# A change to a kernel

A Trainium2 kernel in raw Bass. Each change is traced through the code before it is run; then its result is given, and at the end why.

## The inputs

From the reference program:

~~~python
D_MODEL = 1024
BATCH = 1
SEQ = 512
DEPTH = 1
GRID_W = 64
CTX_LEN = 256
EPS = 1e-6
N_MOD = 6
HG_HEADS = 8
HG_DK = 128
HG_DV = 128
HG_WIDTH = HG_HEADS * HG_DK
HG_CHUNK = 32
CONV_WIDTH = D_MODEL
CONV_K = 3
N_HEADS = 16
N_KV_HEADS = 4
HEAD_DIM = 64
GQA_GROUP = N_HEADS // N_KV_HEADS
ATTN_WIDTH = N_HEADS * HEAD_DIM
KV_WIDTH = N_KV_HEADS * HEAD_DIM
Q_BLOCK = 128
ROPE_THETA = 10000.0
ATTN_SCALE = HEAD_DIM ** -0.5
N_BRANCHES = 3
IN_SPLITS = (HG_WIDTH,) * 5 + (CONV_WIDTH,) * 3 + (ATTN_WIDTH, KV_WIDTH, KV_WIDTH) + (D_MODEL,) * N_BRANCHES
IN_WIDTH = 5 * HG_WIDTH + 3 * CONV_WIDTH + ATTN_WIDTH + 2 * KV_WIDTH + N_BRANCHES * D_MODEL
N_EXPERTS = 16
EXPERT_FF = 1024
CAPACITY_FACTOR = 2
CHUNK = 64
MIX_WIDTH = D_MODEL
POOL_WIDTH = MIX_WIDTH // 2
POOL_WINDOWS = (2, 4, 8, 16)
POOL_GROUPS = len(POOL_WINDOWS)
POOL_GROUP_DIM = POOL_WIDTH // POOL_GROUPS
DN_WIDTH = MIX_WIDTH - POOL_WIDTH
DN_HEADS = 4
DN_HEAD_DIM = DN_WIDTH // DN_HEADS
CONV_K_2 = 4
def setup_inputs(seed=0):
    out = dict(first_inputs(seed))
    for name, value in second_inputs(seed + 1).items():
        if name != "x":
            out[name + "_2"] = value
    return out
def setup_inputs(seed=0):
    import zlib
    import numpy as np
    out = dict(_drawn_inputs(seed))
    spreads = {}
    factors = {'ctx': 6.029,
     'c_ctx': 2.868,
     'hg_norm_g': 4.095,
     'q_norm_g': 8.0,
     'k_norm_g': 8.0,
     'dt_bias_2': 64.0,
     'dn_out_norm_g_2': 4.206,
     'norm_xattn_g_2': 8.0,
     'mem_norm_g_2': 8.0,
     'a_log_2': 8.0,
     'norm_mlp_g_2': 6.505}
    for name, (base, spread) in spreads.items():
        noise = np.random.default_rng([zlib.crc32(name.encode()), seed]).standard_normal(out[name].shape)
        drawn = base * np.exp(spread * noise) if base else spread * noise
        out[name] = jnp.asarray(drawn.astype(out[name].dtype))
    for name, factor in factors.items():
        out[name] = (out[name] * factor).astype(out[name].dtype)
    return out
~~~

## The kernel

This version passes the check below. Parts that the changes do not touch are left out, as marked.

~~~python
from contextlib import ExitStack
import numpy as np
import concourse.bass as bass
from concourse import mybir
F32 = mybir.dt.float32
I32 = mybir.dt.int32
ALU = mybir.AluOpType
ACT = mybir.ActivationFunctionType
AX = mybir.AxisListType.X
P = 128
D = 1024
KC = D // P
S = 512
C = 256
T = C + S
LT, CT_ = S // P, C // P
NT = T // P
# ... lines 18 to 21 left out
NE, CAP = 16, 64
# ... lines 23 to 83 left out
        self.arena, self.at, self.hi = arena, lo, hi
# ... lines 85 to 94 left out
class WeightStream:
# ... lines 96 to 121 left out
    def load(self, eng, name, then=None, between={}):
        ph = self.phases[name]
        n = len(ph["units"])
        for u, (src, dst, _, _) in enumerate(ph["units"]):
            wait(eng, self.used, ph["first"][u])
            eng.dma_start(dst, src(0)).then_inc(self.full[ph["slots"][u]], 16)
# ... lines 128 to 131 left out
        if ph["iters"] > 1:
            with eng.Fori(1, ph["iters"]) as i:
                for u, (src, dst, _, _) in enumerate(ph["units"]):
                    eng.wait_ge(self.used, i * n + ph["again"][u])
                    eng.dma_start(dst, src(i)).then_inc(self.full[ph["slots"][u]], 16)
# ... lines 137 to 143 left out
def mixed_block_kernel(nc, A, out):
    ctx = ExitStack()
    with ctx:
        sems = {}
        def sem(name):
            if name not in sems:
                sems[name] = ctx.enter_context(nc.semaphore(name))
            return sems[name]
# ... lines 152 to 163 left out
        arena = ctx.enter_context(nc.sbuf_tensor("arena", [P, COLS], F32))
        psum = ctx.enter_context(nc.psum_tensor("psum", [P, 8, BANK], F32))
# ... lines 166 to 170 left out
        ident, ones, ones_half, rot = (const(n) for n in ("ident", "ones", "ones_half", "rot"))
        cos, sin, eps, slots = (const(n) for n in ("cos", "sin", "eps", "slots"))
        masks = const("masks").rearrange("p (l t) -> p l t", l=LEVELS + 1)
        vec1 = fix.take(P)
        vec2 = fix.take(P)
# ... lines 176 to 185 left out
        MIXN, XN, MEMN, MLPN, FIN2, PSC, CONV2 = 0, 8, 16, 24, 32, 40, 44
        SH_A, SC_A, G_A, SH_F, SC_F, G_F = range(6)
        lo = 5230
        XT = Carve(arena, lo, lo + 4096).take(KC, S)
        lo += 4096
        HT_LO = lo
        HT = Carve(arena, lo, lo + 6144).take(KC, T)
        lo += 6144
        BT_LO = lo
# ... lines 195 to 239 left out
        def sp_rows(sp, rows, plan, full):
            r = n = 0
            for name, k in plan:
# ... lines 243 to 249 left out
                if name in ("c_ctx", "final_norm_g", "final_norm_g_2"):
                    src = flat.rearrange("(r n) -> r n", n=P)
                elif name in ("conv_w", "conv_w_2"):
                    src = flat[0].rearrange("t (r n) -> (t r) n", n=P)
                else:
                    src = flat.rearrange("l (r n) -> (l r) n", n=P)
                sp.dma_start(rows[r:r + k, :], src).then_inc(full, 16)
# ... lines 257 to 283 left out
        def pe_setup(pe):
            pe.wait_ge(sem("consts_in"), 16)
            pe.wait_ge(sem("rows1_in"), 16 * N_ROWS1)
            pe.transpose(psum[:, 7, 0:123], rows1[0:123, :], ident[0:123, 0:123]).then_inc(once("rows1_turned"), 1)
# ... lines 288 to 291 left out
            pe.transpose(psum[:, 7, 128:128 + 92], rows2[0:92, :], ident[0:92, 0:92]).then_inc(once("rows_turned"), 1)
# ... lines 293 to 302 left out
        def dve_setup(dve):
# ... lines 304 to 320 left out
            dve.tensor_copy(vec2[:, 0:92], psum[:, 7, 128:128 + 92]).then_inc(sem("vectors"), 1)
            for t in range(2, NT):
                dve_turn_tile(dve, t)
        def act_unit_tile(act, t):
# ... lines 325 to 332 left out
            act.activation(x_unit[:, t, :], token_tile(t), ACT.Identity, scale=root).then_inc(sem("x_unit"), 1)
        def act_setup(act):
# ... lines 335 to 339 left out
            act.activation(c_exp, vec1[:, CVEC:CVEC + 16], ACT.Exp, scale=-1.0).then_inc(once("c_exp"), 1)
# ... lines 341 to 379 left out
        def dve_mod_add(dve, r):
            dve.wait_ge(sem("mod_turned"), r + 1)
            turned = psum[:, 7, :].rearrange("p (c j w) -> p c j w", c=4, j=4)
            bias = vec1[:, ADAB + 16 * r:ADAB + 16 * r + 16].rearrange("p (j c) -> p c j", j=4)
# ... lines 384 to 387 left out
        def dve_mod(dve):
# ... lines 389 to 408 left out
        def norm(src, dst, n, scale, shift, bank, work, ready, folded, squares=None, parts=1):
            NORMS.append(dict(src=src, dst=dst, n=n, scale=scale, shift=shift, bank=bank, work=work, ready=ready,
                              folded=folded, squares=dst if squares is None else squares, parts=parts))
            return len(NORMS) - 1
        def sums_until(m):
            return sum(z["parts"] for z in NORMS[:m])
        def folds(m):
            return sum(z["folded"] for j, z in enumerate(NORMS[:m]) if j != n_mix)
# ... lines 417 to 420 left out
        def act_square_chunk(act, m, k):
            z = NORMS[m]
            act.wait_ge(sem(z["ready"](k)[0]), z["ready"](k)[1])
            act.activation(z["squares"][:, k, :], z["src"][:, k, :], ACT.Square).then_inc(sem("squares"), 1)
        def act_root(act, m, bias=None):
            z = NORMS[m]
            r = z["work"][:, 0:z["n"]]
            act.wait_ge(sem("sums"), sums_until(m) + 1)
            act.activation(r, psum[:, z["bank"], 0:z["n"]], ACT.Ln, bias=eps if bias is None else bias, scale=1.0 / D)
            act.drain()
            act.activation(r, r, ACT.Exp, scale=-0.5).then_inc(sem("roots"), 1)
# ... lines 432 to 435 left out
        def dve_fold(dve, m, k):
            z = NORMS[m]
            dve.wait_ge(sem("squares"), KC * m + k + 1)
            dve.tensor_tensor(z["squares"][:, 0, :], z["squares"][:, 0, :], z["squares"][:, k, :], ALU.add)
            dve.drain()
            if k == KC - 2:
                dve.sem_inc(sem("folded"), 1)
        def pe_norm(pe, m):
            z = NORMS[m]
            chunks = (0, KC - 1) if z["folded"] else range(KC)
            if z["folded"]:
                pe.wait_ge(sem("folded"), folds(m) + 1)
            for k in chunks:
                pe.wait_ge(sem("squares"), KC * m + k + 1)
                mm = pe.matmul(psum[:, z["bank"], 0:z["n"]], ones, z["squares"][:, k, :], start=(k == 0), stop=(k == KC - 1))
            mm.then_inc(sem("sums"), 1)
        def dve_norm(dve, m):
            z = NORMS[m]
            r = z["work"][:, 0:z["n"]]
            dve.wait_ge(sem("roots"), sums_until(m) + 1)
            for k in range(KC):
                ins = dve.scalar_tensor_tensor(z["dst"][:, k, :], z["src"][:, k, :], z["scale"](k), r, ALU.mult, ALU.mult)
                if z["shift"] is None:
                    ins.then_inc(sem("normed"), 1)
# ... lines 460 to 463 left out
        def dve_shift(dve, z, k):
            dve.drain()
            dve.tensor_scalar(z["dst"][:, k, :], z["dst"][:, k, :], z["shift"](k), None, ALU.add).then_inc(sem("normed"), 1)
        def normed(eng, m, k):
            eng.wait_ge(sem("normed"), KC * m + k + 1)
        def dve_first(dve):
# ... lines 470 to 581 left out
        def act_hg_copy(act, i, g):
# ... lines 583 to 585 left out
            if is_first(i) and g == 0:
                act.activation(hq_o[:, 0:S], psum[:, 0, :], ACT.Copy)
                act.activation(hq_o[:, S:2 * S], psum[:, 1, :], ACT.Copy).then_inc(sem("hq_copied"), 1)
            else:
                act.activation(hq_o[:, 0:HALF], psum[:, 0, 0:HALF], ACT.Copy).then_inc(sem("hq_copied"), 1)
        def act_hg_gates(act, i):
            act.wait_ge(sem("head_gates"), i + 1)
            wait(act, sem("head_taken"), i)
            src = psum[:, gates_bank(i), :].rearrange("p (d n) -> p d n", d=2)
            act.activation(hp_f[:, :, 0:C], src, ACT.Sigmoid)
            act.activation(hp_k[:, :, 0:C], src, ACT.Sigmoid, scale=-1.0).then_inc(sem("head_gates_out"), 1)
# ... lines 597 to 607 left out
        def act_hg_forget(act, i):
            act.wait_ge(sem("hq_out"), i * 3 + 3)
            src = hq_o.rearrange("p (d n) -> p d n", d=2)
            act.activation(hp_f[:, :, C:T], src, ACT.Sigmoid)
            act.activation(hp_k[:, :, C:T], src, ACT.Sigmoid, scale=-1.0)
        def act_hg_query(act, i):
            done(act, "hg", i, 7)
            act.activation(hp_q, psum[:, 0, :], ACT.Copy).then_inc(sem("head_query"), 1)
# ... lines 616 to 699 left out
        def act_turn_keys(act, i):
            act.wait_ge(sem("keys_turned"), i)
            for b in range(3):
                m = 4 if b < 2 else 2
                ins = act.activation(hw_kt[:, 4 * b:4 * b + m, :],
                                     psum[:, 4 + b, 0:m * P].rearrange("p (a d) -> p a d", a=m), ACT.Copy)
            ins.then_inc(sem("keys_out"), 1)
# ... lines 707 to 734 left out
        def pe_head_norm(pe, i):
            pe.wait_ge(sem("head_squares"), i)
            pe.matmul(psum[:, 6, :], ones, hw_sq, start=True, stop=True).then_inc(sem("head_mean"), 1)
        def act_head_root(act, i):
# ... lines 739 to 741 left out
            act.activation(hw_r, hw_r, ACT.Exp, scale=-0.5).then_inc(sem("head_root"), 1)
# ... lines 743 to 749 left out
        def pe_hg(pe):
# ... lines 751 to 813 left out
        def dve_hg(dve):
# ... lines 815 to 933 left out
        def act_item_root(act, n):
# ... lines 935 to 939 left out
            act.activation(r, r, ACT.Exp, scale=-0.5).then_inc(sem("item_root"), 1)
# ... lines 941 to 981 left out
        def act_swap(act, n):
# ... lines 983 to 985 left out
            for half in range(2):
                rows = slice(64 * half, 64 * half + 64)
                ins = act.activation(a_k[2 * c + 1 - half][rows, at_:at_ + m], psum[rows, item_bank(n), 0:m], ACT.Copy)
            ins.then_inc(sem("swap_out"), 1)
# ... lines 990 to 1009 left out
        def pe_tail(pe):
# ... lines 1011 to 1057 left out
        def dve_tail(dve):
# ... lines 1059 to 1107 left out
        def turned_copy(eng, s, half):
# ... lines 1109 to 1113 left out
            src = score_banks(half).rearrange("p (a n) -> p a n", a=NT)
            ins = eng.tensor_copy(dst, src) if half else eng.activation(dst, src, ACT.Copy)
            ins.then_inc(sem(f"turned_out_{half}"), 1)
# ... lines 1117 to 1128 left out
        def act_values(act, q):
            act.wait_ge(sem("weighted"), q + 1)
            act.activation(cT[:, q, :], psum[:, values_place(q), :], ACT.Copy).then_inc(sem("attended"), 1)
# ... lines 1132 to 1152 left out
        def pe_gate(pe, q, phase):
            u = unit_of_fill(q, 0)
            wa, wb = gate_weights(q)
            sums = gate_sums(q)
# ... lines 1157 to 1184 left out
        def act_gate_copy(act, q):
# ... lines 1186 to 1188 left out
            act.activation(gate_a, psum[:, 6, 0:HALF], ACT.Copy).then_inc(sem("gate_copied"), 1)
# ... lines 1190 to 1208 left out
        def act_gate(act, q):
# ... lines 1210 to 1215 left out
            act.activation(m, m, ACT.Exp, scale=-1.0).then_inc(sem("gate_out"), 2)
# ... lines 1217 to 1242 left out
        def pe_attn(pe):
# ... lines 1244 to 1276 left out
        def dve_attn(dve):
# ... lines 1278 to 1352 left out
        def pe_merge(pe):
# ... lines 1354 to 1387 left out
        def act_merge(act):
            act_values(act, PAIRS_Q - 1)
            for n, (kind, c) in enumerate(MERGE):
# ... lines 1391 to 1394 left out
                act.activation(mg_a[n % 2], psum[:, 4 * (n % 2), 0:HALF], ACT.Copy).then_inc(sem("merge_copied"), 1)
                if kind == "g":
# ... lines 1397 to 1404 left out
                    act.activation(m, m, ACT.Exp, scale=-1.0).then_inc(sem("gate_out"), 1)
# ... lines 1406 to 1411 left out
        def dve_merge(dve):
# ... lines 1413 to 1455 left out
        def pe_seven(pe, wa, wb, sums, x, t, base, first, last, ready=None):
# ... lines 1457 to 1498 left out
        def act_quad(act, g, base, a):
            if g >= 2:
                act.wait_ge(sem("quad_out"), g - 1)
            act.activation(a, psum[:, base, 0:HALF], ACT.Copy).then_inc(sem("quad_copied"), 1)
        def dve_quad(dve, g, base, a, u, o):
            dve.wait_ge(sem("quad_copied"), g + 1)
            recombine(dve, base, a, u, o)
            dve.sem_inc(sem("quad_out"), 1)
# ... lines 1507 to 1525 left out
        bias = rt.take(NE)
# ... lines 1527 to 1543 left out
        def pe_token_sums(pe):
            z = NORMS[n_ffn]
            pe.wait_ge(sem("folded"), folds(n_ffn) + 1)
            for k in (0, KC - 1):
                pe.wait_ge(sem("squares"), KC * n_ffn + k + 1)
# ... lines 1549 to 1551 left out
            mm.then_inc(sem("sums"), 1)
# ... lines 1553 to 1560 left out
        def pe_router(pe):
# ... lines 1562 to 1587 left out
        def act_token_root(act):
            act.wait_ge(sem("sums"), sums_until(n_ffn) + 1)
            act.activation(r_col, psum[:, 4, 0:LT], ACT.Ln, bias=eps, scale=1.0 / D)
            act.drain()
            act.activation(r_col, r_col, ACT.Exp, scale=-0.5).then_inc(sem("roots"), 1)
        def act_router(act):
            await_once(act, "logits_shifted")
            act.activation(aff, aff, ACT.Exp).then_inc(once("aff_exp"), 1)
            for at_, n in enumerate(HTOK_ORDER):
                act.wait_ge(sem("htok"), at_ + 1)
                act.activation(h2tok[:, n // 2, (n % 2) * 512:(n % 2) * 512 + 512], psum[:, n % 4, :], ACT.Identity,
                               scale=r_col[:, n // 2:n // 2 + 1]).then_inc(sem("htok_out"), 1)
        def dve_router(dve):
            dve.sem_inc(sem("normed"), KC)
# ... lines 1602 to 1612 left out
            dve.wait_ge(sem("roots"), sums_until(n_ffn) + 1)
# ... lines 1614 to 1678 left out
        def act_gather(act, i):
            for half in range(2):
                act.wait_ge(sem("gathered"), 2 * i + half + 1)
                for k in range(4 * half, 4 * half + 4):
                    ins = act.activation(xs[i % 2][:, k, :], psum[:, 6 + half, (k % 4) * P:(k % 4 + 1) * P], ACT.Identity,
                                         scale=scale2[:, k:k + 1], bias=mod[:, SH_F * KC + k, 0:1])
                ins.then_inc(sem("gather_out"), 1)
# ... lines 1686 to 1694 left out
        def act_hot_turn(act, i):
            act.wait_ge(sem("hot_turned"), i + 1)
            act.activation(turned_hot[i % 2], psum[:, 6, :], ACT.Copy).then_inc(sem("hot_out"), 1)
# ... lines 1698 to 1738 left out
        def pe_experts(pe):
# ... lines 1740 to 1781 left out
        def act_experts(act):
            act_gather(act, 0)
            for i in range(PAIRS):
                done(act, "experts", 0, PAIR_UNITS * i + 7)
                act.activation(e_gate, banks(0), ACT.Silu).then_inc(sem("expert_silu"), 1)
                for half in range(2):
                    act.wait_ge(sem("hidden_turned"), 2 * i + half + 1)
                    act.activation(e_hidT[:, 4 * half:4 * half + 4, :], psum[:, half, :].rearrange("p (c t) -> p c t", c=4),
                                   ACT.Copy).then_inc(sem("hidden_out"), 1)
# ... lines 1791 to 1794 left out
                act.activation(ys[i % 2], banks(4), ACT.Copy).then_inc(sem("ys_out"), 1)
        def dve_experts(dve):
# ... lines 1797 to 1812 left out
        X2 = Carve(arena, HT_LO, HT_LO + 4096).take(KC, S)
        after = Carve(arena, HT_LO + 4096, HT_LO + 6144)
# ... lines 1815 to 1828 left out
        def dve_mix_fold(dve, k):
            dve.wait_ge(sem("squares"), KC * n_mix + k + 1)
# ... lines 1831 to 1838 left out
        def pe_mix_norm(pe):
# ... lines 1840 to 1842 left out
            for n in range(KC - FOLDED):
                k = FOLDED + n
                pe.wait_ge(sem("squares"), KC * n_mix + k + 1)
                mm = pe.matmul(psum[:, 4, :], mix_columns[:, n, :], X2[:, k, :], start=False, stop=(k == KC - 1))
            mm.then_inc(sem("sums"), 1)
# ... lines 1848 to 1851 left out
        def dve_fin_fold(dve):
            for k in range(1, KC):
                dve.tensor_tensor(X2[:, 0, :], X2[:, 0, :], X2[:, k, :], ALU.add)
                dve.drain()
            dve.sem_inc(once("fin_folded"), 1)
        def pe_fin_sum(pe, bank):
            await_once(pe, "fin_folded")
            pe.matmul(psum[:, bank, :], ones, X2[:, 0, :], start=True, stop=True).then_inc(once("fin_sum"), 1)
        def act_fin_root(act, bank):
            await_once(act, "fin_sum")
            act.activation(fin_root, psum[:, bank, :], ACT.Ln, bias=eps, scale=1.0 / D)
            act.drain()
            act.activation(fin_root, fin_root, ACT.Exp, scale=-0.5).then_inc(once("fin_root"), 1)
        def dve_fin_scale(dve):
            await_once(dve, "fin_root")
            for k in range(KC):
                dve.scalar_tensor_tensor(X2[:, k, :], XT[:, k, :], fin_weight[:, k:k + 1], fin_root, ALU.mult, ALU.mult)
            dve.drain()
        hm = bT
        n_mix = norm(XT, hm, S, lambda k: mix_gain[:, k:k + 1], None, 4, after.take(S),
                     lambda k: ("scatter_out", KC * (PAIRS - 1) + k + 1), True, X2)
# ... lines 1873 to 1902 left out
        def product(pe, name, i, u, x, bank, n=S, m=None):
            ws.arrived(pe, name, i, u)
            w = ws.dst(name, u)
            for k in range(KC):
                if m is not None:
                    normed(pe, m, k)
# ... lines 1909 to 1911 left out
        def pe_in2(pe):
            pe.wait_ge(sem("gates_in"), 48)
            for k in range(KC):
                normed(pe, n_mix, k)
# ... lines 1916 to 1941 left out
        def pe_rows_spread(pe):
# ... lines 1943 to 1947 left out
            for m, (row, rows) in enumerate(((row_b, slice(0, DNH)), (row_c, GATE))):
                for t in range(LT):
                    mm = pe.transpose(psum[:, 7 - m, t * DNH:(t + 1) * DNH],
                                      row[rows, t * P:(t + 1) * P], ident[rows, rows])
            mm.then_inc(once("columns"), 1)
        def pe_l2_sum(pe, m):
# ... lines 1954 to 1956 left out
            pe.matmul(psum[:, 6 + m % 2, :], ones, l2_sq[m % 2], start=True, stop=True).then_inc(sem("l2_sum"), 1)
# ... lines 1958 to 1962 left out
        def act_in2(act):
# ... lines 1964 to 1967 left out
            act.activation(row_t[GATE, :], psum[GATE, 6, :], ACT.Identity, bias=head_par[GATE, 1:2])
            act.activation(head_par[GATE, 0:1], head_par[GATE, 0:1], ACT.Exp).then_inc(once("dt_added"), 1)
# ... lines 1970 to 1972 left out
            act.activation(row_e[GATE, :], row_e[GATE, :], ACT.Exp, scale=-1.0)
            act.drain()
            act.activation(row_e[GATE, :], row_e[GATE, :], ACT.Ln, bias=ones[GATE, 0:1]).then_inc(once("row_ln"), 1)
            act_fin_root(act, 3)
            await_once(act, "spread")
            act.activation(d_gc.rearrange("p (h t) x -> p h (t x)", h=DNH), psum[:, 2:6, :], ACT.Copy).then_inc(once("spread_copied"), 1)
            await_once(act, "d_factors")
            act.activation(d_f[:, 4, :], gcol, ACT.Exp)
            act.activation(d_f[:, 2, :], d_f[:, 3, :], ACT.Exp)
            act.activation(d_f[:, 1, :], d_f[:, 1, :], ACT.Exp)
# ... lines 1983 to 1985 left out
            act.activation(flat(d_c), flat(d_c), ACT.Exp, scale=-1.0).then_inc(once("decays"), 1)
# ... lines 1987 to 1996 left out
        def act_qkv_copy(act, n):
# ... lines 1998 to 2000 left out
            act.activation(cv_x[n % 2], psum[:, 2 + n % 2, :], ACT.Copy).then_inc(sem("qkv_out"), 1)
# ... lines 2002 to 2006 left out
        def act_l2_root(act, m):
# ... lines 2008 to 2010 left out
            act.activation(l2_rt[m % 2], psum[:, 6 + m % 2, :], ACT.Ln, bias=eps)
            act.drain()
            act.activation(l2_rt[m % 2], l2_rt[m % 2], ACT.Exp, scale=-0.5).then_inc(sem("l2_root"), 1)
        def dve_in2(dve):
# ... lines 2015 to 2030 left out
            for m in range(2):
                ins = dve.tensor_copy(d_cols[:, m].rearrange("p h t -> p t h"),
                                      psum[:, 7 - m, 0:HTN].rearrange("p (t h) -> p t h", t=LT))
            ins.then_inc(once("columns_copied"), 1)
# ... lines 2035 to 2064 left out
        def dve_pool(dve, gi):
# ... lines 2066 to 2070 left out
            src = p_u
            for r in range(gi + 1):
                d = 1 << r
                dst = p_s[r % 2]
                dve.tensor_copy(dst[:, 0:d], src[:, 0:d])
                dve.tensor_tensor(dst[:, d:S], src[:, d:S], src[:, 0:S - d], ALU.add)
                dve.drain()
                src = dst
            dve.tensor_tensor(src, src, counts[:, gi, :], ALU.mult)
            dve.drain()
            dve.tensor_tensor(p_mix[gi], src, p_u, ALU.subtract)
            dve.drain()
            dve.sem_inc(sem("pooled"), 1)
        def dve_conv2nd(dve, n):
            i, u = QKV_ORDER[n // 4][1] // 4, n % 4
            x, y = cv_x[n % 2], qkv[:, 4 * i + u, :]
            taps = vec2[:, CONV2:CONV2 + 48].rearrange("p (t i u) -> p t i u", t=4, i=3)
# ... lines 2088 to 2100 left out
        def scale_pool(dve, g):
            dve.wait_ge(sem("pool_mixed"), g + 1)
            dve.tensor_scalar(ydT[:, g, :], psum[:, 4 + g % 2, :], vec2[:, PSC + g:PSC + g + 1], None, ALU.mult)\
# ... lines 2104 to 2128 left out
        def pe_gram(pe, h, src, bank):
            for t in range(LT):
                c = slice(t * P, (t + 1) * P)
                mm = pe.matmul(psum[:, bank, c], qkv[:, 4 + h, c], qkv[:, src + h, c], start=True, stop=True)
            mm.then_inc(sem("gram"), 1)
        def pe_left(pe, l, h):
# ... lines 2135 to 2145 left out
            for t in range(LT):
                m = h * LT + t
                o = psum[:, 2 + h % 2, t * P:(t + 1) * P]
                if l == 0:
                    mm = pe.transpose(o, d_gc[:, m, :], ident)
# ... lines 2151 to 2164 left out
        TURNS = [(4, 0), (4, 1), (4, 2), (4, 3), (8, 0), (8, 1), (8, 2), (8, 3)]
        def pe_turn_kv(pe, n):
            src, h = TURNS[n]
# ... lines 2168 to 2173 left out
            for t in range(LT):
                c = slice(t * P, (t + 1) * P)
                mm = pe.transpose(psum[:, n % 2, c], qkv[:, src + h, c], ident)
            mm.then_inc(sem("kv_turned"), 1)
        def pe_new_values(pe, t):
            for h in range(DNH):
                m = h * LT + t
                mm = pe.matmul(psum[:, 4 + t % 2, h * P:(h + 1) * P], d_u[:, m, :], d_vb[:, m, :], start=(h == 0), stop=(t == 0),
                               skip_group_check=True)
            return mm
        def pe_dn(pe):
# ... lines 2185 to 2228 left out
            for t in range(LT):
                state = d_s2[(t - 1) % 2]
                if t:
                    pe.wait_ge(sem("dn_state"), t)
                    for h in range(DNH):
                        mm = pe.matmul(psum[:, 4 + t % 2, h * P:(h + 1) * P], d_gc[:, h * LT + t, :], state[:, h, :],
                                       start=False, stop=True, skip_group_check=True)
                    mm.then_inc(sem("new_values"), 1)
                if t:
                    pe.wait_ge(sem("dn_out"), t)
                    for h in range(DNH):
                        pe.matmul(psum[:, 7, h * P:(h + 1) * P], state[:, h, :], qkv[:, h, t * P:(t + 1) * P],
                                  start=(h == 0), stop=False, skip_group_check=True)
# ... lines 2242 to 2247 left out
                for h in range(DNH):
                    mm = pe.matmul(psum[:, 7, h * P:(h + 1) * P], d_vn[t % 2][:, h, :], d_b[:, h * LT + t, :],
                                   start=(t == 0 and h == 0), stop=True, skip_group_check=True)
# ... lines 2251 to 2253 left out
        def act_dn(act):
            act.wait_ge(sem("l2_done"), 8)
            act.activation(l2_all, flat(d_gc), ACT.Exp).then_inc(once("row_exp"), 1)
# ... lines 2257 to 2261 left out
            for l in range(1, LEVELS):
                for h in range(DNH):
                    act.wait_ge(sem("left"), DNH * l + h + 1)
                    act.activation(head(d_y, h), tiles(2 + h % 2), ACT.Copy).then_inc(sem("left_out"), 1)
            for h in range(DNH):
                act.wait_ge(sem("w"), h + 1)
                act.activation(head(d_gc, h), tiles(h), ACT.Copy, scale=-1.0).then_inc(sem("w_out2"), 1)
            act.preload_act_table_set("natural_log_exp_and_others")
            for t in range(LT):
                act.wait_ge(sem("dn_sums"), t + 1)
                o = psum[:, 7, :].rearrange("p (h x) -> p h x", h=DNH)
                act.activation(d_y.rearrange("p (h t) x -> p h t x", h=DNH)[:, :, t, :], o, ACT.Copy)
# ... lines 2274 to 2276 left out
            for h in range(DNH):
                act.wait_ge(sem("dn_mean"), h + 1)
                r = flat(head(d_b, h))
                act.activation(r, psum[:, 4 + h, :], ACT.Ln, bias=eps, scale=1.0 / P)
                act.drain()
                act.activation(r, r, ACT.Exp, scale=-0.5).then_inc(sem("dn_root"), 1)
# ... lines 2283 to 2285 left out
        def dve_inverse(dve, l, h):
            if l == 0:
                dve.wait_ge(sem("left"), h + 1)
                dve.tensor_tensor(head(d_u, h), bmid(ident, LT), tiles(2 + h % 2), ALU.subtract)
# ... lines 2290 to 2298 left out
        def dve_turn_kv(dve, n):
            src, h = TURNS[n]
            hs = slice(h * LT, (h + 1) * LT)
            dve.wait_ge(sem("kv_turned"), n + 1)
            if src == 4:
# ... lines 2304 to 2309 left out
        def dve_dn(dve):
            await_once(dve, "row_exp")
            for h in range(DNH):
# ... lines 2313 to 2317 left out
                dve.tensor_tensor(head(d_t, h), bmid(ident, LT), head(d_gc, h), ALU.subtract)
# ... lines 2319 to 2366 left out
        def add_plain(dve, c, bank):
            return dve.tensor_tensor(X2[:, c, :], bank, X2[:, c, :], ALU.add)
        w_out2 = cut(A["w_out_2"][0], P)
        ws.phase("w_out2nd", 2, [((lambda i, u=u: w_out2[i * 4 + u]),) + unit_place(4 + u) for u in range(4)], [4, 5, 6, 7])
        def dve_wout2(dve):
# ... lines 2372 to 2379 left out
            dve_norm(dve, n_mem)
# ... lines 2381 to 2384 left out
        def pe_wout2(pe):
# ... lines 2386 to 2388 left out
            for u in range(4):
# ... lines 2390 to 2392 left out
                if u == 1:
                    for h in range(DNH):
                        pe.wait_ge(sem("dn_out"), LT)
                        pe.matmul(psum[:, 4 + h, :], ones, flat(head(d_c, h)), start=True, stop=True).then_inc(sem("dn_mean"), 1)
# ... lines 2397 to 2403 left out
            for u in range(4):
                if u == 1:
                    pe_norm(pe, n_mem)
# ... lines 2407 to 2411 left out
        hx = Carve(arena, BT_LO, BT_LO + 4096).take(KC, S)
        spare = Carve(arena, HT_LO + 4096, HT_LO + 6144)
        work2 = spare.take(S)
        work3 = spare.take(S)
        xr = Carve(arena, CT_LO, UNIT_LO)
        mem_tok = xr.take(CT_, D)
# ... lines 2418 to 2421 left out
        x_v = xr.take(CT_, D)
# ... lines 2423 to 2426 left out
        n_mem = norm(mem_raw, memT, C, lambda k: vec2[:, MEMN + k:MEMN + k + 1], None, 5, work3,
                     lambda k: ("mem_out", k + 1), False)
        n_x = norm(X2, hx, S, lambda k: vec2[:, XN + k:XN + k + 1], None, 4, work2,
# ... lines 2430 to 2435 left out
        def pe_mem(pe):
            pe.wait_ge(sem("small_in"), 32)
            for k in range(KC):
                if k >= 2:
                    pe.wait_ge(sem("mem_out"), k - 1)
                for t in range(CT_):
                    mm = pe.transpose(psum[:, 6 + k % 2, t * P:(t + 1) * P], mem_tok[:, t, k * P:(k + 1) * P], ident)
# ... lines 2443 to 2447 left out
        def pe_xproj(pe):
# ... lines 2449 to 2456 left out
            pe_norm(pe, n_x)
# ... lines 2458 to 2469 left out
        def act_xproj(act):
            n = 0
            for name, dst in (("xk", lambda u: x_k[:, u, :]), ("xv", lambda u: x_v[:, :, u * P:(u + 1) * P])):
                for u in range(8):
                    done(act, name, 0, u)
                    src = psum[:, n % 2, 0:C]
                    if name == "xv":
                        src = src.rearrange("p (t n) -> p t n", t=CT_)
                    act.activation(dst(u), src, ACT.Copy).then_inc(sem("xproj_out"), 1)
                    n += 1
                    if n == 8:
                        act_root(act, n_x)
            for j in XQ_JOBS:
                act_job(act, j)
        def dve_norm_x(dve):
            z = NORMS[n_x]
            r = z["work"][:, 0:S]
            dve.wait_ge(sem("roots"), sums_until(n_x) + 1)
            for k in range(KC):
                dve.scalar_tensor_tensor(hx[:, k, :], X2[:, k, :], z["scale"](k), r, ALU.mult, ALU.mult)
                if k % 2:
                    dve.drain()
                    dve_token_sums(dve, hx[:, k - 1:k + 1, :], hx_t[:, k // 2])
            dve.drain()
            dve.sem_inc(sem("normed"), KC)
        def dve_xq(dve):
# ... lines 2496 to 2500 left out
        def pe_xattn(pe):
            for s in range(18):
                if s < 16:
                    j, t = s // 4, s % 4
                    if s == 0:
                        pe.wait_ge(sem("quad_out"), 3)
# ... lines 2507 to 2512 left out
                if s >= 2:
                    r = s - 2
                    if r == 0:
                        pe.wait_ge(sem("quad_out"), 4)
# ... lines 2517 to 2519 left out
                    for m in range(CT_):
                        mm = pe.transpose(psum[:, 4 + r % 2, m * P:(m + 1) * P], x_prob[r % 2][:, m * P:(m + 1) * P], ident)
# ... lines 2522 to 2534 left out
        def act_xattn(act):
            for s in range(18):
                if s < 16:
# ... lines 2538 to 2540 left out
                    act.activation(x_prob[s % 2], psum[:, 2 + s % 2, 0:C], ACT.Exp, bias=x_st[:, s % 2, 1:2], scale=XSCALE,
                                   accum_out=x_st[:, 2 + s % 2, 0:1]).then_inc(sem("exps"), 1)
                if s >= 2:
# ... lines 2544 to 2548 left out
                    act.activation(x_pt[j % 2][:, :, t * P:(t + 1) * P], psum[:, 4 + r % 2, 0:C].rearrange("p (m n) -> p m n", m=CT_),
                                   ACT.Copy).then_inc(sem("turned_out_0"), 1)
# ... lines 2551 to 2553 left out
        def act_xvalues(act, j):
            for c in range(2):
                act.wait_ge(sem("weighted"), PAIRS_Q + 2 * j + c + 1)
                act.activation(xoT[:, 2 * j + c, :], psum[:, 6 + c, :], ACT.Copy).then_inc(sem("attended"), 1)
        def dve_xattn(dve):
# ... lines 2559 to 2578 left out
        def pe_xo(pe):
            for j in XO_JOBS:
                pe_job(pe, j, 4)
        def act_xo(act):
            act.preload_act_table_set("natural_log_exp_and_others")
            for g, j in enumerate(XO_JOBS):
                act_job(act, j)
                act.wait_ge(sem("xo_out"), g + 1)
                for k in (2 * g, 2 * g + 1):
                    act.activation(hx[:, k, :], X2[:, k, :], ACT.Identity, scale=vec2[:, MLPN + k:MLPN + k + 1])\
                       .then_inc(sem("normed"), 1)
                for k in (2 * g, 2 * g + 1):
                    act_square_chunk(act, n_mlp, k)
        def dve_xo(dve):
            for g, j in enumerate(XO_JOBS):
                dve_job(dve, j, xo_o)
                pair = X2[:, 2 * g:2 * g + 2, :].rearrange("p c n -> p (c n)")
# ... lines 2596 to 2600 left out
                normed(dve, n_mlp, 2 * g + 1)
                dve_token_sums(dve, hx[:, 2 * g:2 * g + 2, :], hx_t[:, g])
            dve_job_sums(dve, XO_JOBS[-1] + 2)
            dve_fold(dve, n_mlp, 6)
        n_mlp = norm(X2, hx, S, None, None, 1, work2, lambda k: ("xo_out", k // 2 + 1), True,
                     Carve(arena, CT_LO + 8192, CT_LO + 12288).take(KC, S), 2)
        def pe_mlp_sums(pe, part, base):
            z = NORMS[n_mlp]
            if part == 0:
                pe.wait_ge(sem("folded"), folds(n_mlp) + 1)
                pe.wait_ge(sem("squares"), KC * n_mlp + KC)
            for k in (0, KC - 1):
                mm = pe.matmul(psum[:, base + 1, HALF:S], ones, z["squares"][:, k, HALF * part:HALF * part + HALF],
                               start=False, stop=(k == KC - 1), skip_group_check=True)
            mm.then_inc(sem("sums"), 1)
        def act_mlp_root(act, part, base):
            r = work2[:, HALF * part:HALF * part + HALF]
            act.wait_ge(sem("sums"), sums_until(n_mlp) + part + 1)
            act.activation(r, psum[:, base + 1, HALF:S], ACT.Ln, bias=eps, scale=1.0 / D)
            act.drain()
            act.activation(r, r, ACT.Exp, scale=-1.0).then_inc(sem("roots"), 1)
        FF = 4 * D
        w_up2 = cut(A["w_up_2"][0], P)
        w_dn2 = A["w_down_2"][0].rearrange("(h b k p) (g c n) -> h g b c p k n", h=2, b=2, p=P, c=2, n=P)
        for half in range(2):
# ... lines 2626 to 2632 left out
        hx_t = XT.rearrange("p (q s) (h n) -> p q (s h) n", q=4, h=2)
# ... lines 2634 to 2643 left out
        JOBS = [("xq", g, 0, 2 * g) for g in range(4)] + [("xo", g, 0, 2 * g) for g in range(4)]
        XQ_JOBS, XO_JOBS = range(0, 4), range(4, 8)
        for half in range(2):
            JOBS += [(f"up_{half}", g, 0, 2 * g) for g in range(8)]
            JOBS += [(f"down_{half}", g, b, 4 * g + 2 * b) for g in range(4) for b in range(2)]
        LAST_OF = [j for j, (name, g, b, u) in enumerate(JOBS) if name[:4] != "down" or b == 1]
        def group_of(j):
            return len([i for i in LAST_OF if i < j])
# ... lines 2652 to 2661 left out
        def pe_job(pe, j, tokens):
# ... lines 2663 to 2667 left out
            if b == 0 and n >= 2:
                pe.wait_ge(sem("quad_out"), n - 1)
# ... lines 2670 to 2672 left out
                pe.wait_ge(sem("token_sums"), tokens)
            else:
                x, t = (xoT, xo_t) if name == "xo" else (hx, hx_t)
                if g == 0 and name != "up_1":
                    ready = lambda pe, q: pe.wait_ge(sem("token_sums"), tokens + q + 1)
                if j in (UP_0 + 1, UP_0 + 2):
                    ready = lambda pe, q: pe_mlp_sums(pe, j - UP_0 - 1, 4 * (n % 2)) if q == 3 else None
            pe_seven(pe, *job_weights(j), mlp_sums[j % 2], x, t, 4 * (n % 2), b == 0, j in LAST_OF, ready)\
                .then_inc(sem("weights_used"), 2)
        def act_job(act, j):
            name, g, b, u = JOBS[j]
            n = group_of(j)
            done(act, name, 0, u + 1)
            act_quad(act, n, 4 * (n % 2), quad_a[n >= 8][n % 2])
        def dve_job(dve, j, o):
            n = group_of(j)
            dve_quad(dve, n, 4 * (n % 2), quad_a[n >= 8][n % 2], quad_u[n >= 8], o)
        UP_0 = 8
        def pe_mlp(pe):
            for j in range(UP_0, len(JOBS)):
                name, g, b, u = JOBS[j]
                if j in (UP_0 + 3, UP_0 + 4):
                    pe.wait_ge(sem("roots"), sums_until(n_mlp) + j - UP_0 - 2)
                pe_job(pe, j, 8 if name == "up_0" else 12 + 8 * int(name[-1]) + 4 * b + 4)
        def act_mlp(act):
            for j in LAST_OF:
                name, g, b, u = JOBS[j]
                if j < UP_0:
                    continue
                act_job(act, j)
                if j in (UP_0 + 1, UP_0 + 2):
                    act.wait_ge(sem("quad_out"), group_of(j) + 1)
                    act_mlp_root(act, j - UP_0 - 1, 4 * (group_of(j) % 2))
                if name == "down_1" and g:
                    act_square_chunk(act, n_last, 2 * g - 2)
                    act_square_chunk(act, n_last, 2 * g - 1)
# ... lines 2709 to 2715 stand in the diff
                if name[0] == "u":
                    pair = act2[:, 2 * g:2 * g + 2, :]
                    o = pair.rearrange("p c n -> p (c n)")
                    dve_job(dve, j, o)
                    dve.scalar_tensor_tensor(o, o, 0.0, o, ALU.max, ALU.mult)
                    dve.drain()
                    dve_token_sums(dve, pair, act_t[:, g])
                elif b == 1:
                    dve_job(dve, j, mlp_o)
                    xx = X2[:, 2 * g:2 * g + 2, :]
                    oo = mlp_o.rearrange("p (c n) -> p c n", c=2)
                    if j == UP_0 + 9:
                        dve.wait_ge(sem("roots"), sums_until(n_mlp) + 2)
                    dve.tensor_tensor(oo, oo, bmid(work2, 2), ALU.mult)
                    dve.drain()
# ... lines 2731 to 2765 stand in the diff
                    sp.wait_ge(sem(f"last_out_{half}"), t + 1)
                sp.dma_start(out[0].rearrange("(t p) d -> t p d", p=P)[t], out_tok[:, t, :]).then_inc(sem("stored"), 16)
# ... lines 2768 to 2775 stand in the diff
        SP_STEPS.insert(5, sp_router)
        SP_STEPS.insert(1 + 1 + 1 + list(ws.phases).index('pool2'), sp_small2)
        SP_STEPS.append(sp_last)
        POOL_STEPS = [pool_hg, pool_merge]
        block = ctx.enter_context(nc.Block())
        @block.sync
        def _(sp):
            for step in SP_STEPS:
                step(sp)
        @block.tensor
        def _(pe):
            for step in PE_STEPS:
                step(pe)
        @block.vector
        def _(dve):
            for step in DVE_STEPS:
                step(dve)
        @block.scalar
        def _(act):
            for step in ACT_STEPS:
                step(act)
        @block.gpsimd
        def _(pool):
            for step in POOL_STEPS:
                step(pool)
_INS = ["x", "c", "ctx", "c_ctx", "ada_w", "ada_b", "norm1_g", "norm2_g", "w_in", "hg_lb_logits", "hg_norm_g", "conv_w",
        "q_norm_g", "k_norm_g", "w_proj_a", "w_proj_b", "w_proj_c", "w_out", "router_w", "w_gate", "w_up", "w_down",
        "final_norm_g", "mem_2", "norm_mix_g_2", "w_in_2", "w_pool_2", "pool_scale_2", "conv_w_2", "a_log_2",
        "dt_bias_2", "dn_out_norm_g_2", "w_out_2", "norm_xattn_g_2", "mem_norm_g_2", "w_xq_2", "w_xk_2", "w_xv_2",
        "w_xo_2", "norm_mlp_g_2", "w_up_2", "w_down_2", "final_norm_g_2"]
def kernel(**inputs):
    import concourse.bacc as _bacc
    from concourse.bass_utils import run_bass_kernel_spmd as _run
    nc = _bacc.Bacc("TRN2", target_bir_lowering=False, num_devices=1)
    arrays, args = {}, {}
# ... lines 2811 to 2816 left out
    out = nc.dram_tensor("out", (1, S, D), F32, kind="ExternalOutput").ap()
# ... lines 2818 to 2820 left out
~~~

## The check

Each version is built for the chip and then run in the instruction-level simulator with its race detector on. The run must end, and the outputs must be finite and agree with the reference within bounds. A version can fail by a data race, a semaphore race, a deadlock, NaN or inf, wrong values, a read of memory that it has not written, or a refusal by the build. The simulator fills memory that was never written with NaN and refuses most reads of bytes that still belong to an earlier tile. The race detector takes semaphore waits and drains, with what follows from them, as order. Queue order serves between TensorE's matmuls and transposes, except in the row-tile case below; on another engine it does not order a compute instruction's write after an earlier compute instruction's read, whatever the distance. It also counts as data races, when nothing orders them, two engines on one PSUM bank and 32-partition quadrant, reads included; two matmuls from different row tiles of one tiling mode into one bank and quadrant; and two Pool instructions in which different Q7 cores both read or both write the same 16 partitions, the cores being counted from each operand's start partition. A wait on an engine's compute instruction covers its earlier compute instructions. Most reads of SBUF or PSUM bytes last written under another tensor's name are refused, padding included.

## Change 1, to the kernel above

~~~diff
--- before.py
+++ after.py
@@ -2709,7 +2709,10 @@
         def act_last_root(act):
             act_square_chunk(act, n_last, KC - 2)
             act_square_chunk(act, n_last, KC - 1)
-            act_root(act, n_last)
+            act.wait_ge(sem("sums"), sums_until(n_last) + 1)
+            act.activation(last_r, psum[:, 7, 0:LT], ACT.Ln, bias=eps, scale=1.0 / D)
+            act.drain()
+            act.activation(last_r, last_r, ACT.Exp, scale=-0.5).then_inc(sem("roots"), 1)
         def dve_mlp(dve):
             for j in range(UP_0, len(JOBS)):
                 name, g, b, u = JOBS[j]
@@ -2731,35 +2734,58 @@
                     ins = dve.tensor_tensor(xx, xx, oo, ALU.add)
                     if name == "down_1":
                         ins.then_inc(sem("down_out"), 1)
-                        for k in ((), (1,), (2, 3), (4, 5, 6))[g]:
+                        dve.drain()
+                        for k in (2 * g, 2 * g + 1):
+                            dve.tensor_scalar(XT[:, k, :], X2[:, k, :], vec2[:, FIN2 + k:FIN2 + k + 1], None, ALU.mult)\
+                               .then_inc(sem("normed"), 1)
+                        for k in ((), (1,), (2, 3), (4, 5))[g]:
                             dve_fold(dve, n_last, k)
+                        if g == 3:
+                            dve.sem_inc(sem("folded"), 1)
                     else:
                         dve.drain()
                 if j + 2 < len(JOBS):
                     dve_job_sums(dve, j + 2)
-        n_last = norm(X2, hx, S, lambda k: vec2[:, FIN2 + k:FIN2 + k + 1], None, 2, work2,
-                      lambda k: ("down_out", k // 2 + 1), True)
+        n_last = norm(X2, hx, S, None, None, 7, work3, lambda k: ("down_out", k // 2 + 1), True)
+        last_r = work3[:, 0:LT]
         out_tok = Carve(arena, CT_LO, CT_LO + 4096).take(LT, D)
+        def pe_last_turn(pe, t, half):
+            normed(pe, n_last, 4 * half + 3)
+            for c in range(4):
+                mm = pe.transpose(psum[:, 4 * half + t, c * P:(c + 1) * P], XT[:, 4 * half + c, t * P:(t + 1) * P], ident)
+            mm.then_inc(sem("last_turned"), 1)
+        def pe_last_sums(pe, k):
+            pe.wait_ge(sem("squares"), KC * n_last + k + 1)
+            for t in range(LT):
+                mm = pe.matmul(psum[:, 7, t:t + 1], hx[:, k, t * P:(t + 1) * P], ones[:, 0:1],
+                               start=(k == 0 and t == 0), stop=(k == KC - 1), skip_group_check=True)
+            return mm
         def pe_last(pe):
-            for n in range(8):
-                if n < 2:
-                    normed(pe, n_last, 4 * n + 3)
-                if n >= 4:
-                    pe.wait_ge(sem(f"last_out_{n % 2}"), (n - 2) // 2)
-                for c in range(4):
-                    mm = pe.transpose(psum[:, n % 4, c * P:(c + 1) * P], hx[:, 4 * (n % 2) + c, (n // 2) * P:(n // 2 + 1) * P], ident)
-                mm.then_inc(sem("last_turned"), 1)
-        def last_copy(eng, n):
-            eng.wait_ge(sem("last_turned"), n + 1)
-            dst, src = out_tok[:, n // 2, (n % 2) * 512:(n % 2) * 512 + 512], psum[:, n % 4, :]
-            ins = eng.activation(dst, src, ACT.Copy) if n % 2 else eng.tensor_copy(dst, src)
-            ins.then_inc(sem(f"last_out_{n % 2}"), 1)
+            groups = len(LAST_OF)
+            pe.wait_ge(sem("quad_out"), groups - 1)
+            for t in range(LT):
+                pe_last_turn(pe, t, 0)
+            pe.wait_ge(sem("quad_out"), groups)
+            for t in range(LT - 1):
+                pe_last_turn(pe, t, 1)
+            pe.wait_ge(sem("folded"), folds(n_last) + 1)
+            for k in (0, KC - 2, KC - 1):
+                mm = pe_last_sums(pe, k)
+            mm.then_inc(sem("sums"), 1)
+            pe.wait_ge(sem("roots"), sums_until(n_last) + 1)
+            pe_last_turn(pe, LT - 1, 1)
         def act_last(act):
-            for n in range(1, 8, 2):
-                last_copy(act, n)
+            act.wait_ge(sem("roots"), sums_until(n_last) + 1)
+            for t in range(LT):
+                act.wait_ge(sem("last_turned"), LT + t + 1)
+                act.activation(out_tok[:, t, 512:1024], psum[:, 4 + t, :], ACT.Identity, scale=last_r[:, t:t + 1])\
+                   .then_inc(sem("last_out_1"), 1)
         def dve_last(dve):
-            for n in range(0, 8, 2):
-                last_copy(dve, n)
+            dve.wait_ge(sem("roots"), sums_until(n_last) + 1)
+            for t in range(LT):
+                dve.wait_ge(sem("last_turned"), t + 1)
+                dve.tensor_scalar(out_tok[:, t, 0:512], psum[:, t, :], last_r[:, t:t + 1], None, ALU.mult)\
+                   .then_inc(sem("last_out_0"), 1)
         def sp_last(sp):
             for t in range(LT):
                 for half in range(2):
@@ -2768,8 +2794,8 @@
             sp.wait_ge(sem("stored"), 16 * LT)
         def N(f, m):
             return lambda e: f(e, m)
-        PE_STEPS = [pe_setup, pe_hg, pe_tail, pe_attn, pe_merge, pe_router, pe_experts, pe_mix_norm, pe_in2, pe_dn, pe_wout2, pe_xproj, pe_xattn, pe_xo, pe_mlp, N(pe_norm, n_last), pe_last]
-        DVE_STEPS = [dve_setup, dve_mod, dve_first, dve_hg, dve_tail, dve_attn, dve_merge, dve_router, dve_experts, N(dve_norm, n_mix), dve_in2, dve_dn, dve_wout2, dve_norm_x, dve_xq, dve_xattn, dve_xo, dve_mlp, N(dve_norm, n_last), dve_last]
+        PE_STEPS = [pe_setup, pe_hg, pe_tail, pe_attn, pe_merge, pe_router, pe_experts, pe_mix_norm, pe_in2, pe_dn, pe_wout2, pe_xproj, pe_xattn, pe_xo, pe_mlp, pe_last]
+        DVE_STEPS = [dve_setup, dve_mod, dve_first, dve_hg, dve_tail, dve_attn, dve_merge, dve_router, dve_experts, N(dve_norm, n_mix), dve_in2, dve_dn, dve_wout2, dve_norm_x, dve_xq, dve_xattn, dve_xo, dve_mlp, dve_last]
         ACT_STEPS = [act_setup, act_hg, act_tail, act_attn, act_merge, act_router, act_experts, act_mix_norm, act_in2, act_dn, N(act_norm, n_mem), N(act_squares, n_x), act_xproj, act_xattn, act_xo, act_mlp, act_last_root, act_last]
         BETWEEN = {"mod": {1: sp_setup_late}, "merge": {3: sp_x_again}, "experts": {SLOTS.index(0) - 1: sp_await_w_out}}
         SP_STEPS = [sp_setup] + [lambda e, n=n: ws.load(e, n, sp_mod_late if n == "hg" else None, BETWEEN.get(n, {})) for n in ws.phases]
~~~

### Trace

**Step 1. The hunks, in order.**
- `act_last_root`: the call to `act_root` becomes a Ln/drain/Exp on `last_r` from `psum[:, 7, 0:LT]`. It waits on `sums` and increments `roots`.
- `dve_mlp`: in `down_1`, a drain is added, then two `tensor_scalar` writes of `XT[:, k, :]` that increment `normed`. The folds stop at k=5, and an explicit increment of `folded` comes at g=3.
- `n_last`: scale None, bank 7 instead of 2, work buffer `work3` instead of `work2`. `last_r = work3[:, 0:LT]` is new.
- `pe_last`: transposes now read `XT` into banks 0-3 (half 0) and 4-7 (half 1). `pe_last_sums` writes four columns of bank 7. New waits are on `quad_out`, `folded`, `squares` and `roots`; the waits on `last_out_*` go.
- `act_last` and `dve_last`: scaled evacuations into `out_tok`.
- The step lists drop `pe_norm` and `dve_norm` for `n_last`.

**Step 2. Is the root read in the right layout?** `pe_last_sums` uses `hx[:, k, t*P:(t+1)*P]` as the stationary operand and `ones[:, 0:1]` as the moving one. By the Trainium skill's matmul rule, `lhsT.T @ rhs`, the output is 128 tokens by 1, the channel sum of one chunk. Column t thus holds the sums for tokens 128t to 128t+127, and `last_r[:, t:t+1]` is a per-token column. The transposed output tile has tokens on partitions, so a per-partition scale fits. `scale=1.0 / D`, `bias=eps` and Exp with -0.5 give the same root as `act_root`.

**Step 3. Does the accumulation in bank 7 hold?** The sequence is k=0: t=0 with start, t=1,2,3 without; then k=6 and k=7, none with start. The Trainium skill's PSUM page says that the starting matmul clears the bank's bits, and that a later one without it overwrites where a bit is clear and adds where it is set. Columns 1-3 find clear bits at k=0 and overwrite, then add at 6 and 7. Nothing else starts a group in bank 7 in between: the half-1 turns before the sums reach banks 4, 5 and 6 only.

**Step 4. Are all eight chunks counted?** Folds: g=0 none; g=1 k=1; g=2 k=2,3; g=3 k=4,5. Chunk 0 then holds 0-5. PE adds 0, 6 and 7, which makes eight. `dve_fold` increments `folded` only when `k == KC - 2`, which no longer occurs here, and the explicit `sem_inc` at g=3 replaces it. It follows the drain inside the k=5 fold, so chunk 0 is complete. One increment matches `folds(n_last) + 1`.

**Step 5. Can the folds and squares deadlock?** At g=3, ACT runs `act_job` and then squares 4 and 5, which need `down_out` 3, set at g=2. DVE at g=3 increments `down_out` to 4, writes `XT`, then waits for squares 5 and 6 in count, both from that ACT work. ACT then squares 6 and 7 on `down_out` 4. PE waits for counts +1, +7 and +8. DVE waits on none of the new PE work before `folded`. The chain ends at `sums`, then `roots`, then the last turn.

**Step 6. The `quad_out` counts.** `LAST_OF` has 8 + 2*(8+4) = 32 entries. Group 30 has base 0 and group 31 has base 4. `quad_out` ≥ 31 means DVE has finished group 30, and DVE itself followed ACT's copy through `quad_copied`. Half 0 then writes banks 0-3 while group 31 is read in banks 4-7. `quad_out` ≥ 32 frees banks 4-7. The body of `recombine` is left out; its drain before `sem_inc` cannot be seen, though PE's reuse wait `n - 1` in `pe_job` rests on that same signal.

**Step 7. Is `XT` free when DVE writes it?** `hx_t` is a view of all of `XT`: 4*4*256 = 4096 words. PE reads it through `up_1`. DVE writes `XT` in `down_1` g=0 only after `dve_job`, whose `quad_copied` wait follows ACT's `done`, which follows PE's `weights_used` for that job. A wait covers PE's earlier instructions, so the `up_1` reads are over. DVE's own older writes lie behind many drains. The placement of `act_t` and `act2` is left out; `act_t` is written in `up_1` while `hx_t` is still to be read, so it cannot share `XT`.

**Step 8. Does each XT write read finished X2?** `ins` writes `xx`; the new `dve.drain()` stands before the `tensor_scalar`. The scalar `vec2[:, FIN2 + k:...]` is [P,1] fp32 in SBUF, which VectorE takes. ACT's square of the same X2 chunk is only another read.

**Step 9. `normed` values.** There are 2 increments per g, 8 in all. Half 0 needs +4, reached at g=1; half 1 needs +8, at g=3. Could a wait on `normed` be met by ACT's `n_mlp` increments? ACT's eight are followed by DVE through `normed(dve, n_mlp, 2 * g + 1)`, whose last trip requires all eight, so the two producers are ordered. While PE transposes chunks 0-3, DVE may write chunks 4-7, which are other bytes.

**Step 10. Bank 7 handover.** PE sums, then `sums`; ACT Ln reads bank 7, drains, and Exp increments `roots`; PE waits for `roots` and only then runs `pe_last_turn(pe, 3, 1)` into bank 7. No PE write meets the ACT read. While that turn runs, ACT reads banks 4-6 and DVE reads 0-3.

**Step 11. Evacuation counts.** `last_turned`: half 0 gives 1-4, half 1 t=0..2 gives 5-7, the last gives 8. DVE t waits for t+1; ACT t waits for 5+t. ACT t=3 waits for 8, which PE posts after `roots`, already posted by ACT before `act_last`. `last_out_0` and `last_out_1` each reach 4, matching `t + 1` in `sp_last`. The removed PE waits protected reused banks; now each of eight banks receives one tile.

**Step 12. `work3` and `out_tok`.** `last_r` is written by Ln before any read, under the arena's name. Lines that may reuse `work3` are left out, but the Ln follows `sums`, which follows `folded` (DVE drained), the final squares (ACT) and all earlier PE work, so older users on those three engines are ordered. `out_tok` is written after `roots`, which inherits the same order. Both evacuations read PSUM and write SBUF, legal for VectorE and ScalarE.

**Step 13. Weighing.** Nothing above leads to a failure. The riskiest new access is the last transpose into bank 7, beside ACT's read of the sums; `pe.wait_ge(sem("roots"), sums_until(n_last) + 1)` closes it. The next is the `XT` overwrite, closed by the `quad_copied` wait in `dve_quad`. What remains is unseen placement of the MLP buffers. The forecast is a pass.

Verdict before the run: it passes the check (chance of passing: 88 in 100).

### Result

The version passed the check. It also gave the right result on a Trainium2 chip.

## Why change 1 passed

A near version failed with a data race:

~~~text
RaceCondition: Single-core race (core 0)
READ(arena) without proper synchronization with prior op WRITE(arena) which is Activation instruction #763, but this READ is only synchronized with Activation instructions through #762.
Prior Instruction I-13491 : ACT Activation out=[dt.float32@arena_set+13934:[[53000, 128], [1, 4]]] in=[dt.float32@arena_set+13934:[[53000, 128], [1, 4]], 0, -0.5, 0] func=ActivationFunctionType.Exp  update:S[roots]++1
[cut]
~~~

From that version to this one:

~~~diff
--- before.py
+++ after.py
@@ -2776,4 +2776,5 @@
             pe_last_turn(pe, LT - 1, 1)
         def act_last(act):
+            act.wait_ge(sem("roots"), sums_until(n_last) + 1)
             for t in range(LT):
                 act.wait_ge(sem("last_turned"), LT + t + 1)
~~~

The easiest place to break was ScalarE reading its own result. `act_last_root` ends with `act.activation(last_r, last_r, ACT.Exp, scale=-0.5).then_inc(sem("roots"), 1)`, and `act_last` at once uses `scale=last_r[:, t:t + 1]` on the same queue. The line that keeps it right is `act.wait_ge(sem("roots"), sums_until(n_last) + 1)`, the only line in which the two versions differ.

Without it, the first trip waits only for `last_turned` at 5. PE posts that before its own wait on `roots`, so it says nothing about the Exp. The near run's message names that Exp as Activation #763, writing `[1, 4]`, the four columns of `last_r`, with `S[roots]++1`. The unnamed READ is synchronised only through #762; it is likely the first scaled copy in `act_last`, and #762 likely lies on the far side of the `act.drain()` before the Exp.

The rule comes from the message, and the Trainium skill's VectorE page agrees: a ScalarE accumulator output used as the next op's `scale` was measured stale. The near version on a chip: not run. DVE has the same wait in `dve_last`, and PE in `pe_last`.

The trace in hindsight. The pass was foreseen, but the deciding pair was never examined. Step 11 is false in "already posted by ACT before `act_last`": the increment fires when the Exp completes, and without the added wait the near run shows a read not ordered behind it. Step 12 orders `out_tok` by `roots` yet no step asks what orders ACT's read of `last_r`, and step 13 ranks bank 7 riskiest instead. The recounts hold: 32 groups, eight chunks, `normed` +4 and +8, `last_turned` 8. Step 6 rested on the unseen `recombine`, steps 7 and 12 on unseen buffer placement; the run settles these for the simulator, and the chip result was right.

To carry over. When a change makes ScalarE use a column it has just computed as the `scale` of its next activations, check for a wait that covers the producer or an explicit `act.drain()` between them; queue order, or another engine's semaphore posted independently, does not order that read.
